# A change to a kernel

A Trainium2 kernel in raw Bass. Each change is traced through the code before it is run; then its result is given, and at the end why.

## The inputs

From the reference program:

~~~python
D_MODEL = 2048
BATCH = 1
SEQ = 512
DEPTH = 2
N_MIXERS = 2
BLOCK = 128
NEG_INF = -1e30
RMS_EPS = 1e-6
FOX_HEAD_DIM = 64
FOX_HEADS = D_MODEL // FOX_HEAD_DIM
FOX_WIDTH = FOX_HEADS * FOX_HEAD_DIM
FOX_IN = 4 * FOX_WIDTH + FOX_HEADS
SWA_HEAD_DIM = 64
SWA_Q_HEADS = D_MODEL // SWA_HEAD_DIM
SWA_KV_HEADS = SWA_Q_HEADS // 8
SWA_GROUP = SWA_Q_HEADS // SWA_KV_HEADS
SWA_WINDOW = 128
SWA_WIDTH = SWA_Q_HEADS * SWA_HEAD_DIM
SWA_KV_WIDTH = SWA_KV_HEADS * SWA_HEAD_DIM
SWA_IN = 2 * SWA_WIDTH + 2 * SWA_KV_WIDTH
ROPE_THETA = 500000.0
ROT_DIM = SWA_HEAD_DIM // 4
N_FOX_LAYERS = (DEPTH + 1) // 2
N_SWA_LAYERS = DEPTH // 2
DEPTH_2 = 1
CHUNK = 64
D_RWKV = D_MODEL // 2
D_HGRN = D_MODEL - D_RWKV
RWKV_HEAD = 64
RWKV_HEADS = D_RWKV // RWKV_HEAD
DECAY_RANK = max(32, int(round(1.8 * D_RWKV ** 0.5 / 32)) * 32)
A_RANK = max(32, int(round(1.8 * D_RWKV ** 0.5 / 32)) * 32)
VRES_RANK = max(32, int(round(1.3 * D_RWKV ** 0.5 / 32)) * 32)
HGRN_EXPAND = 128
def setup_inputs(seed=0):
    out = dict(first_inputs(seed))
    for name, value in second_inputs(seed + 1).items():
        if name != "x":
            out[name + "_2"] = value
    return out
def setup_inputs(seed=0):
    import zlib
    import numpy as np
    out = dict(_drawn_inputs(seed))
    spreads = {}
    factors = {'norm_g': 6.604,
     'swa_sinks': 34.329,
     'final_g': 2.683,
     'w_decay_up_2': 8.0,
     'a0_2': 7.577,
     'a_up_2': 2.82,
     'k_k_2': 45.332,
     'k_a_2': 6.186,
     'ln_x_w_2': 20.57,
     'ln_x_b_2': 47.664,
     'g_norm_w_2': 15.595,
     'ln_b_2': 2.809}
    for name, (base, spread) in spreads.items():
        noise = np.random.default_rng([zlib.crc32(name.encode()), seed]).standard_normal(out[name].shape)
        drawn = base * np.exp(spread * noise) if base else spread * noise
        out[name] = __import__('jax').numpy.asarray(drawn.astype(out[name].dtype))
    for name, factor in factors.items():
        out[name] = (out[name] * factor).astype(out[name].dtype)
    return out
~~~

## The kernel

This version passes the check below. Parts that the changes do not touch are left out, as marked.

~~~python
from contextlib import ExitStack
import numpy as np
import concourse.bass as bass
from concourse import mybir
F32 = mybir.dt.float32
BF16 = mybir.dt.bfloat16
U8 = mybir.dt.uint8
ALU = mybir.AluOpType
ACT = mybir.ActivationFunctionType
AX_X = mybir.AxisListType.X
P = 128
D = 2048
SEQ = 512
# ... lines 14 to 18 left out
GH = N // HD
# ... lines 20 to 22 left out
CH = 128
NCH = SEQ // CH
# ... lines 25 to 39 left out
def at(i, rate, k):
    return k if i is None else i * rate + k
def build(nc, a, out):
    with ExitStack() as ctx:
# ... lines 44 to 63 left out
        class Carve:
            def __init__(self, region, at_=0):
                self.region, self.at = region, at_
            def __call__(self, *shape, dt=F32):
                n = int(np.prod(shape))
                words = n if dt == F32 else (n * 2 + 3) // 4
                v = self.region[:, self.at:self.at + words]
                self.at += words
                assert self.at <= self.region.shape[1], self.at
# ... lines 73 to 83 left out
        taken = [sem("taken0"), sem("taken1")]
# ... lines 85 to 93 left out
        def barrier(name, eng):
            phases[name] += 1
            eng.drain().then_inc(phase_end[name], 1)
            for other, s in phase_end.items():
                if other != name:
                    eng.wait_ge(s, phases[name])
        class Steps:
            def __init__(self, eng, s):
                self.eng, self.s, self.base, self.n, self.i, self.rate = eng, s, 0, 0, None, 0
            def __call__(self, ins):
                self.n += 1
                ins.then_inc(self.s, 1)
                self.eng.wait_ge(self.s, at(self.i, self.rate, self.base + self.n))
            def enter(self, i, rate):
                self.base += self.n
                self.n, self.i, self.rate = 0, i, rate
            def leave(self, rounds):
                assert self.n == self.rate, f"steps per round: {self.n}, not {self.rate}"
                self.base, self.n, self.i = self.base + rounds * self.rate, 0, None
        class Gemm:
            def __init__(self, tally, i=None, jrate=0, urate=0):
                self.t, self.i, self.jr, self.ur, self.u = tally, i, jrate, urate, 0
            def claim(self, eng):
                n = self.t.uses + self.u
                self.u += 1
                eng.wait_ge(taken[n % 2], at(self.i, self.ur // 2, n // 2))
                return banks[n % 2]
            def bank(self, u):
                n = self.t.uses + u
                return banks[n % 2], taken[n % 2]
            def product(self, eng, j):
                eng.wait_ge(gemm_done, at(self.i, self.jr, self.t.jobs + j + 1))
                return self.bank(j)
            def wait_taken(self, eng, u):
                n = self.t.uses + u
                eng.wait_ge(taken[n % 2], at(self.i, self.ur // 2, n // 2 + 1))
            def close(self, rounds, jobs, uses):
                self.t.jobs += jobs * rounds
                self.t.uses += uses * rounds
        class Turns:
            def __init__(self, tally, i=None, rate=0):
                self.t, self.i, self.rate, self.n = tally, i, rate, 0
            def claim(self, eng):
                n = self.n
                self.n += 1
                eng.wait_ge(tr_out[n % 2], at(self.i, self.rate // 2, self.t.turns // 2 + n // 2))
                return banks[6 + n % 2]
            def wait(self, eng, n):
                eng.wait_ge(tr_done, at(self.i, self.rate, self.t.turns + n + 1))
                return banks[6 + n % 2], tr_out[n % 2]
            def wait_out(self, eng, n):
                eng.wait_ge(tr_out[n % 2], at(self.i, self.rate // 2, self.t.turns // 2 + n // 2 + 1))
# ... lines 146 to 148 left out
        class Slots:
            def __init__(self, i=None, rate=0):
                self.i, self.rate, self.n = i, rate, 0
            def wait(self, pe, s):
                k = PE_T.slots + s
                pe.wait_ge(w_full[k % SLOTS], at(self.i, 16 * self.rate // SLOTS, 16 * (k // SLOTS + 1)))
# ... lines 155 to 192 left out
        masks = ws[:, nm.at:nm.at + MASKS * P].bitcast(mybir.dt.int32)
# ... lines 194 to 225 left out
        def norm_out_t(eng, tr, t, dst, par):
            for q in range(4):
                turn = 4 * t + q
                if turn % 2 == par:
                    bank, out_sem = tr.wait(eng, turn)
                    to = chan(dst)[:, 4 * q:4 * q + 4, t * P:(t + 1) * P]
                    frm = bank[:].rearrange("p (k s) -> p k s", k=4)
                    (eng.activation(to, frm, ACT.Copy) if par == 0 else eng.tensor_copy(to, frm)).then_inc(out_sem, 1)
        def norm_out(eng, n, dst, par, tally):
            tr = Turns(tally)
            for t in range(TT):
                norm_out_t(eng, tr, t, dst, par)
# ... lines 238 to 321 left out
        UNITS = GH * TT
        s_done = {m: sem(f"scores_done_{m}") for m in ("fox", "swa")}
        max_ready = {m: sem(f"max_ready_{m}") for m in ("fox", "swa")}
        probs = {m: sem(f"probs_ready_{m}") for m in ("fox", "swa")}
        av_done = {m: sem(f"av_done_{m}") for m in ("fox", "swa")}
        y_ready = {m: sem(f"y_ready_{m}") for m in ("fox", "swa")}
# ... lines 328 to 333 left out
        nmax, rsum, den, rden = ac(UNITS), ac(UNITS), ac(UNITS), ac(UNITS)
        both = ac.at
        kt_, vt, c3g, ones3 = ac(4, N), ac(TT, N), ac(GH, N, dt=BF16), ac(P, dt=BF16)
        ac.at = both
# ... lines 338 to 340 left out
        sinkb, sk8, nsk8, nmax2, esink = ac(FOX_HEADS), ac(GH), ac(GH), ac(UNITS), ac(UNITS)
# ... lines 342 to 346 left out
        TR = {"fox": UNITS + 4, "swa": UNITS + 10}
        def attn_pe(pe, m, ht):
            with pe.Fori(0, GROUPS) as i:
# ... lines 350 to 368 left out
                        mm.then_inc(tr_done, 1)
                    pe.wait_ge(q_in, i + 1)
                    for ct in range(4):
                        bank = tr.claim(pe)
                        for t in range(TT):
                            mm = pe.transpose(bank[:, t * P:(t + 1) * P], qtok[:, t, ct * P:(ct + 1) * P], ident[:])
                        mm.then_inc(tr_done, 1)
                    for n in (4, 5):
                        tr.wait_out(pe, n)
                def scores(u):
# ... lines 379 to 385 stand in the diff
                        pe.matmul(bank[:, 0:nk], ones3, c3g[:, h, 0:nk], start=False, stop=False)
                    wide = P if m == "fox" or b == 0 else 2 * P
# ... lines 388 to 394 stand in the diff
                    mm.then_inc(tr_done, 1)
                obank = {}
                def values(u):
                    h, b = divmod(u, TT)
                    k0, nk = keys(m, b)
                    if b == 0:
                        obank[h] = g.claim(pe)
                    tr.wait_out(pe, T0[m] + u)
                    for kb in range(nk // P):
                        v = vt[:, k0 // P + kb, h * HD:(h + 1) * HD] if m == "fox" else kvtok[:, k0 // P + kb, HD:2 * HD]
                        mm = pe.matmul(obank[h][:, b * HD:(b + 1) * HD], probt[:, u % 2, kb * P:(kb + 1) * P], v,
                                       start=(kb == 0), stop=(kb == nk // P - 1))
                    mm.then_inc(av_done[m], 1)
                for n in range(UNITS + 3):
                    if n < UNITS:
                        scores(n)
                    if 2 <= n < UNITS + 2:
# ... lines 412 to 418 stand in the diff
                        mm = pe.transpose(bank[:, ct * P:(ct + 1) * P], yt[:, t, ct * P:(ct + 1) * P], ident[:])
                    mm.then_inc(tr_done, 1)
                assert g.u == JR[m][1] and tr.n == TR[m]
            g.close(GROUPS, *JR[m]), sl.close(GROUPS), tr.close(TR[m], GROUPS)
# ... lines 423 to 429 stand in the diff
                else:
                    eng.activation(probt[:, u % 2, 0:nk], bank[:, 0:nk], ACT.Copy).then_inc(out_sem, 1)
        def y_out(eng, i, m, tr, dst):
            for t in range(TT):
                if t % 2 == (eng is nc.vector):
                    bank, out_sem = tr.wait(eng, T0[m] + UNITS + t)
                    to = chan(dst)[:, bass.ds(i * 4, 4), t * P:(t + 1) * P]
                    frm = bank[:].rearrange("p (k s) -> p k s", k=4)
                    (eng.tensor_copy(to, frm) if eng is nc.vector else
                     eng.activation(to, frm, ACT.Copy)).then_inc(out_sem, 1)
        def attn_act(act, st, m, dst):
            with act.Fori(0, GROUPS) as i:
# ... lines 442 to 445 left out
                        bank, out_sem = g.product(act, ct)
                        st(act.activation(qz[0:HD, ct, 0, :], bank[0:HD, :], ACT.Copy, scale=0.125))
                        act.activation(qz[HD:P, ct, 1, :], bank[HD:P, :], ACT.Copy, scale=0.125).then_inc(out_sem, 1)
                    for t in range(TT):
                        bank, out_sem = g.product(act, 8 + t)
                        act.activation(vt[:, t, :], bank[:], ACT.Copy).then_inc(out_sem, 1)
                else:
                    for t in range(TT):
                        bank, out_sem = g.product(act, t)
                        act.activation(kvtok[:, t, :], bank[:, 0:P], ACT.Copy).then_inc(out_sem, 1)
# ... lines 456 to 462 stand in the diff
                if m == "swa":
                    bank, out_sem = tr.wait(act, 0)
                    act.activation(kt2[:, 0:2 * P], bank[:, 0:2 * P], ACT.Copy).then_inc(out_sem, 1)
                    for ct in (0, 2):
                        bank, out_sem = tr.wait(act, 2 + ct)
                        st(act.activation(qz[0:HD, ct, 0, :], bank[0:HD, :], ACT.Copy))
                        act.activation(qz[HD:P, ct, 1, :], bank[HD:P, :], ACT.Copy).then_inc(out_sem, 1)
                for n in range(UNITS + 2):
                    if n < UNITS:
                        h, b = divmod(n, TT)
                        nk = keys(m, b)[1]
                        act.wait_ge(max_ready[m], i * UNITS + n + 1)
                        act.wait_ge(tr_done, at(i, TR[m], ACT_T.turns + (T0[m] + n - 2 if n >= 3 else 0)))
                        act.activation(prob[:, n % 3, 0:nk], banks[2 + n % 4][:, 0:nk], ACT.Exp,
                                       bias=(nmax if m == "fox" else nmax2)[:, n:n + 1],
                                       accum_out=rsum[:, n:n + 1]).then_inc(probs[m], 1)
# ... lines 479 to 486 left out
        def attn_dve(dve, st, m, dst):
# ... lines 488 to 491 left out
            with dve.Fori(0, GROUPS) as i:
# ... lines 493 to 519 left out
                        g.wait_taken(dve, j)
                    rope(qtok.rearrange("p t (h d) -> p t h d", h=GH), GH).then_inc(q_in, 1)
                for t in range(TT):
                    bank, out_sem = g.product(dve, JR[m][0] - 4 + t)
                    dve.wait_ge(sig_in[m], i * 4 + t + 1)
                    dve.tensor_tensor(gate[:, t, :], bank[:], gate[:, t, :], ALU.mult).then_inc(out_sem, 1)
                if m == "swa":
                    bank, out_sem = tr.wait(dve, 1)
                    dve.tensor_copy(kt2[:, 2 * P:4 * P], bank[:, 0:2 * P]).then_inc(out_sem, 1)
                    for ct in (1, 3):
                        bank, out_sem = tr.wait(dve, 2 + ct)
# ... lines 531 to 538 stand in the diff
                        st(dve.tensor_tensor(den[:, c], rsum[:, c], esink[:, c], ALU.add))
                    st(dve.reciprocal(rden[:, c], (den if m == "swa" else rsum)[:, c]))
                    bank, out_sem = g.bank(JR[m][0] + h)
                    dve.tensor_tensor(yt[:, :, h * HD:(h + 1) * HD],
                                      bank[:, 0:TT * HD].rearrange("p (t d) -> p t d", t=TT),
                                      rden[:, c].unsqueeze(2).broadcast_to([P, TT, HD]), ALU.mult).then_inc(out_sem, 1)
                for n in range(UNITS + 5):
                    if n < UNITS:
                        h, b = divmod(n, TT)
                        nk = keys(m, b)[1]
                        dve.wait_ge(s_done[m], i * UNITS + n + 1)
# ... lines 550 to 556 left out
                    if 2 <= n < UNITS + 2:
                        attn_turn_out(dve, i, m, tr, n - 2)
                    if n >= 8 and n % 4 == 0:
                        head_out(n // 4 - 2)
                for j in (GH - 2, GH - 1):
                    g.wait_taken(dve, JR[m][0] + j)
                dve.tensor_tensor(yt, yt, gate, ALU.mult).then_inc(y_ready[m], 1)
                y_out(dve, i, m, tr, dst)
            st.leave(GROUPS)
            g.close(GROUPS, *JR[m]), tr.close(TR[m], GROUPS)
        def attn_pool(pool, st, m):
            if m == "fox":
# ... lines 569 to 575 stand in the diff
                pool.dma_start(cos_, a["cos"]).then_inc(rope_in, 16)
# ... lines 577 to 583 stand in the diff
        NH = HALF // HD
        wa_ready, sh_ready = sem("wa_ready"), sem("shifted")
        rw_in, sq_ready, cc_ready = sem("rw_params_in"), sem("kk_squared"), sem("decay_sums_ready")
        ea_in_ready, exps_ready, ea_ready = sem("decay_before_ready"), sem("exps_ready"), sem("decay_before_exp")
        bk_ready, bz_ready, rkr_ready = sem("b_and_k_ready"), sem("bz_and_kz_ready"), sem("rkr_ready")
        zsig, prep_done, round_done = sem("z_sigmoid"), sem("prep_done"), sem("rwkv_round_done")
        ch_done, ch_act, ch_dve = sem("chunk_products"), sem("chunk_out_act"), sem("chunk_out_dve")
        o_sq, o_root, o_ready = sem("o_var_ready"), sem("o_root"), sem("o_ready")
        vsh_ready = sem("v_shifted")
        rc_ = Carve(ws)
        kz, vtm, btm, ktm = rc_(CT, 2, SEQ), rc_(TT, HALF), rc_(TT, HALF), rc_(TT, HALF)
# ... lines 595 to 601 left out
        omka, gexp, bonus = rc_(CT), rc_(CT, NCH), rc_(TT, NH)
        osum, ovar, oroot, orstd = rc_(TT * NH), rc_(TT * NH), rc_(TT * NH), rc_(TT * NH)
        wa_mu = rc_(1)
        shared_at = rc_.at
        lw, cs_, cc, ep, em, ea, asg, kk, sq = [rc_(SEQ) for _ in range(9)]
        rc_.at = shared_at
# ... lines 608 to 610 left out
        rc_.at = shared_at
        w_wa = rc_(KT, P)
        rc2 = Carve(r2, 8 * SEQ)
        ar, bz = rc2(CT, NCH, 2, P), rc2(CT, 2, SEQ)
# ... lines 615 to 627 left out
        def keep_where(dve, to, mask, frm):
            dve.sem_inc(held, 1)
# ... lines 630 to 647 left out
            act.activation(wa[0:RANK, :], wa[0:RANK, :], ACT.Tanh).then_inc(wa_ready, 1)
        ROUNDS = RW // HALF
        RJ, RT_ = (16, 16), 8
        CHUNK = [(f"G{h}", 2 + h % 2, "dve") for h in range(NH)] + [("L", 4, "dve")]
        for lv in range(1, LEVELS):
            CHUNK += [(f"W{lv}", 5, "act")] + [(f"X{lv}", 2, "dve")] * (lv < LEVELS - 1) + [(f"T{lv}", 3, "dve")]
        CHUNK += [("R", 4, "act"), ("U", 5, "dve"), ("O", 2, "act"), ("S", 3, "dve")]
        CN = {"pe": len(CHUNK), "act": sum(e == "act" for *_, e in CHUNK), "dve": sum(e == "dve" for *_, e in CHUNK)}
        CBANK = {name: banks[b] for name, b, _ in CHUNK}
        def ch_count(who, name):
            upto = [x for x, *_ in CHUNK].index(name) + 1
# ... lines 659 to 665 stand in the diff
            with pe.Fori(0, ROUNDS) as i:
                g, tr, sl = Gemm(PE_T, i, *RJ), Turns(PE_T, i, RT_), Slots(i, 8)
# ... lines 668 to 674 stand in the diff
                        mm = pe.transpose(bank[:, t * P:(t + 1) * P], vsh[:, ct, t * P:(t + 1) * P], ident[:])
                    mm.then_inc(tr_done, 1)
                for ct in range(CT):
                    for w in range(2):
                        bank = g.claim(pe)
                        pe.matmul(bank[:], up[:, w, ct * P:(ct + 1) * P], wa, start=True, stop=True).then_inc(gemm_done, 1)
                    pe.wait_ge(sq_ready, i * 2 + ct + 1)
                    bank = g.claim(pe)
                    pe.matmul(bank[:], bones, sq, start=True, stop=True).then_inc(gemm_done, 1)
                    pe.wait_ge(bk_ready, i * 4 + 2 * ct + 2)
                    for x in (bt, kt2_):
                        bank = tr.claim(pe)
                        for t in range(TT):
                            mm = pe.transpose(bank[:, t * P:(t + 1) * P], x[:, t * P:(t + 1) * P], ident[:])
                        mm.then_inc(tr_done, 1)
                    pe.wait_ge(rkr_ready, i * 2 + ct + 1)
                    bank = g.claim(pe)
                    for t in range(TT):
                        mm = pe.matmul(bank[:, 2 * t:2 * t + 2], sq[:, t * P:(t + 1) * P], bones2, start=True, stop=True)
# ... lines 694 to 700 stand in the diff
                        mm = pe.matmul(CBANK[name][:, h * P:(h + 1) * P], lhs[:, h, 0:P], rhs[:, h, :], start=True, stop=True)
                    mm.then_inc(ch_done, 1)
                for c in range(NCH):
                    tk = slice(c * P, (c + 1) * P)
                    ch_wait(pe, "act", i, c, None)
                    ch_wait(pe, "dve", i, c, None)
                    for h in range(NH):
                        if h >= 2:
                            ch_wait(pe, "dve", i, c, f"G{h - 2}")
                        bank = CBANK[f"G{h}"]
                        both_ = ar[:, h // 2, c, :, :].rearrange("p x t -> p (x t)")
                        pe.matmul(bank[:, 0:2 * P], bz[:, h // 2, h % 2, tk], both_, start=True, stop=True)
                        pe.matmul(bank[:, 2 * P:4 * P], kz[:, h // 2, h % 2, tk], both_, start=True,
                                  stop=True).then_inc(ch_done, 1)
# ... lines 715 to 717 left out
                    mm.then_inc(ch_done, 1)
# ... lines 719 to 730 left out
                    mm.then_inc(ch_done, 1)
# ... lines 732 to 736 left out
                    mm.then_inc(ch_done, 1)
# ... lines 738 to 745 left out
                    mm.then_inc(ch_done, 1)
# ... lines 747 to 750 left out
                    mm.then_inc(ch_done, 1)
# ... lines 752 to 754 left out
                    for t in range(TT):
                        mm = pe.transpose(bank[:, t * P:(t + 1) * P], o_tm[:, t, ct * P:(ct + 1) * P], ident[:])
                    mm.then_inc(tr_done, 1)
                assert (g.u, tr.n) == (RJ[1], RT_), (g.u, tr.n)
            g.close(ROUNDS, *RJ), sl.close(ROUNDS), tr.close(RT_, ROUNDS)
        def tok_out(eng, tr, n, to):
            bank, out_sem = tr.wait(eng, n)
            frm = bank[:].rearrange("p (t c) -> p t c", t=TT)
            (eng.tensor_copy(to, frm) if eng is nc.vector else eng.activation(to, frm, ACT.Copy)).then_inc(out_sem, 1)
        def rwkv_act(act, st, dst):
# ... lines 765 to 785 stand in the diff
                    act.activation(asg, bank[:], ACT.Sigmoid, bias=par[:, ct, A0:A0 + 1]).then_inc(out_sem, 1)
                    bank, out_sem = g.product(act, 10 + 4 * ct)
                    act.activation(ep, bank[:], ACT.Sqrt).then_inc(out_sem, 1)
                    act.wait_ge(cc_ready, i * 4 + 2 * ct + 2)
                    act.activation(em, cc, ACT.Exp, scale=-1.0).then_inc(exps_ready, 1)
                    act.activation(gexp[:, ct, :], gexp[:, ct, :], ACT.Exp).then_inc(exps_ready, 1)
                    act.wait_ge(ea_in_ready, i * 2 + ct + 1)
                    act.activation(ea, ea, ACT.Exp).then_inc(exps_ready, 1)
                    act.wait_ge(rkr_ready, i * 2 + ct + 1)
                    act.activation(ep, cc, ACT.Exp).then_inc(exps_ready, 1)
# ... lines 796 to 802 left out
                for c in range(NCH):
                    for lv in range(1, LEVELS):
                        ch_wait(act, "pe", i, c, f"W{lv}")
                        act.activation(wsb.rearrange("p h n -> p (h n)"), CBANK[f"W{lv}"][:], ACT.Copy).then_inc(ch_act, 1)
                    ch_wait(act, "pe", i, c, "R")
                    act.activation(r0s, CBANK["R"][:, 0:HALF], ACT.Copy).then_inc(ch_act, 1)
                    ch_wait(act, "pe", i, c, "O")
                    act.activation(o_tm[:, c, :], CBANK["O"][:, 0:HALF], ACT.Copy).then_inc(ch_act, 1)
# ... lines 811 to 817 left out
        def rwkv_dve(dve, st, dst):
            dve.wait_ge(bones_in, 64)
            for z in (bz, kz):
                st(dve.memset(z[0:HD, :, 1, :], 0.0))
                st(dve.memset(z[HD:P, :, 0, :], 0.0))
            with dve.Fori(0, ROUNDS) as i:
                g, tr = Gemm(DVE_T, i, *RJ), Turns(DVE_T, i, RT_)
                st.enter(i, 67)
                dve.wait_ge(rw_in, i * 64 + 64)
                to = [rsh, rsh, ksh, ksh, vsh, vsh, sz, sz]
                for j in range(8):
# ... lines 829 to 835 stand in the diff
                st(dve.tensor_tensor(sz.rearrange("p c s -> p (c s)"), sz.rearrange("p c s -> p (c s)"),
                                     o_tm.rearrange("p t n -> p (t n)"), ALU.mult))
                tok_out(dve, tr, 1, vtm[:, :, P:2 * P])
                st(dve.tensor_scalar(omka, par[:, :, K_A], -1.0, 1.0, ALU.mult, ALU.add))
                for ct in range(CT):
                    pc = [par[:, ct, x:x + 1] for x in range(10)]
                    g.wait_taken(dve, 8 + 4 * ct)
                    st(dve.tensor_scalar(lw, cs_, -EXP_HALF, None, ALU.mult))
                    st(dve.tensor_tensor_scan(cs_, reset, lw, 0.0, ALU.mult, ALU.add))
                    c3v = cs_.rearrange("p (c t) -> p c t", c=NCH)
                    ccv = cc.rearrange("p (c t) -> p c t", c=NCH)
                    mid = CH // 2 - 1
                    dve.tensor_tensor(ccv, c3v, c3v[:, :, mid:mid + 1].broadcast_to([P, NCH, CH]),
                                      ALU.subtract).then_inc(cc_ready, 1)
                    dve.wait_ge(cc_ready, i * 4 + 2 * ct + 1)
                    st(dve.tensor_copy(gexp[:, ct, NCH - 1:NCH], cc[:, SEQ - 1:SEQ]))
                    dve.tensor_tensor(gexp[:, ct, 0:NCH - 1], ccv[:, 0:NCH - 1, CH - 1], c3v[:, 1:NCH, mid],
# ... lines 853 to 855 left out
                    if ct:
                        dve.wait_ge(gemm_done, at(i, RJ[0], DVE_T.jobs + 12))
# ... lines 858 to 866 left out
                    dve.sem_inc(rkr_ready, 1)
                    dve.wait_ge(exps_ready, i * 8 + 4 * ct + 4)
                    kkv, eav = kk.rearrange("p (c t) -> p c t", c=NCH), ea.rearrange("p (c t) -> p c t", c=NCH)
                    st(dve.scalar_tensor_tensor(ar[:, ct, :, 0, :], kkv, -1.0, eav, ALU.mult, ALU.mult))
                    st(dve.tensor_tensor(ar[:, ct, :, 1, :], rsh[:, ct, :].rearrange("p (c t) -> p c t", c=NCH),
                                         ep.rearrange("p (c t) -> p c t", c=NCH), ALU.mult))
                    st(dve.tensor_tensor(kk, kk, asg, ALU.mult))
                    if ct:
                        dve.wait_ge(bz_ready, i * 8 + 4)
                        dve.wait_ge(tr_done, at(i, RT_, DVE_T.turns + 4))
# ... lines 877 to 883 left out
                    dve.sem_inc(prep_done, 1)
                st(dve.memset(m4, 0.0))
                st(dve.memset(stbd, 0.0))
                dve.sem_inc(prep_done, 1)
                idb = ident[:].unsqueeze(1).broadcast_to([P, NH, P])
                for c in range(NCH):
# ... lines 890 to 895 left out
                    for h in range(NH):
                        ch_wait(dve, "pe", i, c, f"G{h}")
                        keep_where(dve, m4[:, h, :], tril4[:], CBANK[f"G{h}"][:]).then_inc(ch_dve, 1)
# ... lines 899 to 901 left out
                    merge(xx, lmask[:, 0, :], "L").then_inc(ch_dve, 1)
                    for lv in range(1, LEVELS):
                        if lv < LEVELS - 1:
                            ch_wait(dve, "pe", i, c, f"X{lv}")
                            merge(xx, lmask[:, lv, :], f"X{lv}").then_inc(ch_dve, 1)
                        ch_wait(dve, "pe", i, c, f"T{lv}")
                        merge(xt, lmaskt[:, lv, :], f"T{lv}").then_inc(ch_dve, 1)
                    ch_wait(dve, "pe", i, c, "U")
                    dve.tensor_copy(us, CBANK["U"][:, 0:HALF]).then_inc(ch_dve, 1)
# ... lines 911 to 913 left out
                    dve.scalar_tensor_tensor(stbd[:, 1, :], stmp[:, 1, :], gexp[:, 1, c:c + 1], bmask,
                                             ALU.mult, ALU.mult).then_inc(ch_dve, 1)
                ch_wait(dve, "act", i, NCH - 1, "S")
# ... lines 917 to 922 left out
                ch_wait(dve, "pe", i, NCH - 1, "S")
# ... lines 924 to 930 left out
                st(dve.tensor_tensor(tmp, vtm.rearrange("p t (h d) -> p (t h) d", h=NH),
                                     bonus.rearrange("p t h -> p (t h)").unsqueeze(2).broadcast_to(sh), ALU.mult))
                dve.tensor_tensor(o3, o3, tmp, ALU.add).then_inc(o_ready, 1)
                bank, out_sem = tr.wait(dve, 7)
                o_t = chan(dst)[:, bass.ds(i * CT, CT), :]
                dve.tensor_copy(chan(dst)[:, bass.ds(i * CT + 1, 1), :].rearrange("p o s -> p (o s)"), bank[:]).then_inc(out_sem, 1)
                tr.wait_out(dve, 6)
                tr.wait_out(dve, 7)
                dve.tensor_tensor(o_t, o_t, sz, ALU.mult).then_inc(round_done, 1)
            st.leave(ROUNDS)
# ... lines 941 to 947 stand in the diff
                pool.dma_start(up, row("rw_up").rearrange("o p c n -> p (o c) n")).then_inc(rw_in, 16)
                pool.dma_start(gnw, row("gn_w").broadcast_to([P, HALF])).then_inc(rw_in, 16)
                pool.dma_start(gnb, row("gn_b").broadcast_to([P, HALF])).then_inc(rw_in, 16)
        HJ, HT = (10, 10), 4
        hp_in, h_sig, h_qs = sem("hgrn_params_in"), sem("h_sigmoid"), sem("h_q_ready")
        h_lf, h_ln, h_b, h_exp, h_dif = sem("h_log_in"), sem("h_log_out"), sem("h_sums"), sem("h_exps"), sem("h_level_in")
        h_lexp, h_mix, h_att, h_att_out = sem("h_level_exp"), sem("h_mix_ready"), sem("h_att_done"), sem("h_att_out")
        h_kd, h_prod, h_o, h_s = sem("h_kd_ready"), sem("h_products"), sem("h_o_out"), sem("h_state_out")
        h_sq, h_root, h_ready, h_done, h_begin = (sem("h_sq_ready"), sem("h_root"), sem("h_ready"), sem("hgrn_round_done"),
                                                  sem("h_zeroed"))
# ... lines 958 to 960 left out
        mix = [hc(CT, SEQ) for _ in range(2)]
        att = hc(CT, NCH, CH)
        hs_ = hc(CT, P)
        hgl = hc(CT, NCH)
        hpar, lbc = hc(CT, 2), hc(CT, 8)
        hss, hroot, hrstd = hc(TT * CT), hc(TT * CT), hc(TT * CT)
        hreset = hc(SEQ)
        LB, OML, LLB, L1M = 4, 5, 6, 7
        def flat(x):
            return x.rearrange("p c s -> p (c s)")
# ... lines 971 to 977 stand in the diff
                g, tr, sl = Gemm(PE_T, i, *HJ), Turns(PE_T, i, HT), Slots(i, 8)
                weights(pe, g, sl, chan(ht), HALF, by_channel=True)
                weights(pe, g, sl, chan(ht), HALF, by_channel=True)
                weights(pe, g, sl, chan(ht), HALF, by_channel=False)
                weights(pe, g, sl, chan(ht), HALF, by_channel=True)
                pe.wait_ge(h_begin, i + 1)
# ... lines 984 to 990 stand in the diff
                            pe.wait_ge(h_qs, i * 2 + 2)
                        for c in range(NCH):
                            tk = slice(c * P, (c + 1) * P)
                            lhs, rhs = (mix[lv % 2], mix[lv % 2]) if lv < LEVELS else (hk, qs)
                            mm = pe.matmul(banks[2 + n % 2][:, tk], lhs[:, ct, tk], rhs[:, ct, tk], start=True, stop=True)
                        mm.then_inc(h_att, 1)
                pe.wait_ge(h_kd, i * 2 + 2)
                for ct in range(CT):
                    bank = tr.claim(pe)
# ... lines 1000 to 1013 stand in the diff
                        mm = pe.matmul(banks[4][:, cs], att[:, ct, c, :], itm[:, c, cs], start=False, stop=True)
                    mm.then_inc(h_prod, 1)
                    for ct in range(CT):
                        cs = slice(ct * P, (ct + 1) * P)
                        mm = pe.matmul(banks[5][:, cs], kdtm[:, c, cs], itm[:, c, cs], start=True, stop=True)
                    mm.then_inc(h_prod, 1)
                pe.wait_ge(h_ready, i + 1)
                for ct in range(CT):
                    bank = tr.claim(pe)
                    for t in range(TT):
                        mm = pe.transpose(bank[:, t * P:(t + 1) * P], ho[:, t, ct * P:(ct + 1) * P], ident[:])
                    mm.then_inc(tr_done, 1)
                assert (g.u, tr.n) == (HJ[1], HT)
            g.close(ROUNDS, *HJ), sl.close(ROUNDS), tr.close(HT, ROUNDS)
        def hgrn_act(act, st, dst):
# ... lines 1029 to 1035 stand in the diff
                for ct in range(CT):
                    bank, out_sem = g.product(act, 2 + ct)
                    st(act.activation(hk[:, ct, :], bank[:], ACT.Sigmoid, scale=-1.0))
                    act.activation(hf[:, ct, :], bank[:], ACT.Copy).then_inc(out_sem, 1)
                for t in range(TT):
                    bank, out_sem = g.product(act, 4 + t)
                    act.activation(itm[:, t, :], bank[:, 0:HALF], ACT.Copy).then_inc(out_sem, 1)
                act.wait_ge(h_lf, i * 6 + 1)
                act.activation(lbc[:, :, 1], lbc[:, :, 0], ACT.Exp).then_inc(h_ln, 1)
                act.wait_ge(h_lf, i * 6 + 3)
                act.activation(lbc[:, :, LLB], lbc[:, :, LLB], ACT.Ln).then_inc(h_ln, 1)
# ... lines 1047 to 1064 left out
                for c in range(NCH):
                    act.wait_ge(h_prod, i * 8 + 2 * c + 1)
                    act.activation(ho[:, c, :], banks[4][:, 0:HALF], ACT.Copy).then_inc(h_o, 1)
# ... lines 1068 to 1074 left out
        def hgrn_dve(dve, st, dst):
            st(dve.memset(flat(att.rearrange("p c n t -> p c (n t)")), 0.0))
            with dve.Fori(0, ROUNDS) as i:
# ... lines 1078 to 1110 left out
                dve.sem_inc(h_lf, 1)
# ... lines 1112 to 1118 left out
                dve.tensor_tensor(flat(kd).rearrange("p (n t) -> p n t", t=CH), b8[:, :, CH - 1:CH].broadcast_to(
                    [P, CT * NCH, CH]), b8, ALU.subtract).then_inc(h_b, 1)
# ... lines 1121 to 1138 left out
                def level_out(lv):
                    for ct in range(CT):
                        n = CT * lv + ct
                        dve.wait_ge(h_att, i * 16 + n + 1)
                        keep_where(dve, att[:, ct, :, :], lmaskt[:, lv, :].unsqueeze(1).broadcast_to([P, NCH, CH]),
                                            banks[2 + n % 2][:].rearrange("p (n t) -> p n t", n=NCH)).then_inc(h_att_out, 1)
# ... lines 1145 to 1158 left out
                dve.tensor_tensor(flat(kd), flat(kd), flat(hk), ALU.mult).then_inc(h_kd, 1)
                dve.sem_inc(h_kd, 1)
                for ct in range(CT):
                    bank, out_sem = g.bank(8 + ct)
                    dve.wait_ge(h_sig, i * 4 + 2 + ct + 1)
                    dve.scalar_tensor_tensor(hz[:, ct, :], hf[:, ct, :], hpar[:, ct, 1:2], bank[:],
                                             ALU.mult, ALU.mult).then_inc(out_sem, 1)
                tok_out(dve, tr, 1, kdtm[:, :, P:2 * P])
                for c in range(NCH):
                    dve.wait_ge(h_prod, i * 8 + 2 * c + 2)
                    for ct in range(CT):
# ... lines 1170 to 1176 stand in the diff
                dve.tensor_reduce(hss, m3, AX_X, ALU.add).then_inc(h_sq, 1)
                dve.wait_ge(h_root, i + 1)
                st(dve.reciprocal(hrstd, hroot))
                dve.tensor_tensor(h3, h3, hrstd.unsqueeze(2).broadcast_to([P, TT * CT, P]), ALU.mult).then_inc(h_ready, 1)
                bank, out_sem = tr.wait(dve, 3)
                o_t = chan(dst)[:, bass.ds(i * CT + 8, CT), :]
                dve.tensor_copy(chan(dst)[:, bass.ds(i * CT + 9, 1), :].rearrange("p o s -> p (o s)"), bank[:]).then_inc(out_sem, 1)
                tr.wait_out(dve, 2)
                tr.wait_out(dve, 3)
                for j in (8, 9):
                    g.wait_taken(dve, j)
                dve.tensor_tensor(o_t, o_t, hz, ALU.mult).then_inc(h_done, 1)
# ... lines 1189 to 1208 left out
            for t in range(TT):
                st(dve.tensor_scalar(s[:, t, :], s[:, t, :], mv[:, t, 0:1], lrstd[:, t:t + 1], ALU.subtract, ALU.mult))
                st(dve.tensor_tensor(s[:, t, :], s[:, t, :], ln_w, ALU.mult))
                dve.tensor_tensor(s[:, t, :], s[:, t, :], ln_b, ALU.add).then_inc(ln_ready, 1)
        def ln_act(act):
            act.wait_ge(ln_var, TT)
            act.activation(lroot, mv[:, :, 1], ACT.Sqrt, bias=eps[LN_EPS]).then_inc(ln_root, 1)
        block = ctx.enter_context(nc.Block())
        @block.sync
        def _(sp):
# ... lines 1219 to 1224 stand in the diff
                for s in range(SLOTS):
                    sp.wait_ge(w_free, i * SLOTS + (s - 6))
                    sp.dma_start(wring[:, s, :], a["w"][bass.ds(i * SLOTS + s, 1)].rearrange("o p n -> p (o n)")
                                 ).then_inc(w_full[s], 16)
            for t in range(TT):
                sp.wait_ge(ln_ready, t + 1)
                sp.dma_start(out[t * P:(t + 1) * P, :], tok(r1)[:, t, :]).then_inc(ln_out, 16)
            sp.wait_ge(ln_out, 16 * TT)
        CONSTS = 5 * 16
        @block.tensor
# ... lines 1235 to 1380 left out
~~~

## The check

Each version is built for the chip and then run in the instruction-level simulator with its race detector on. The run must end, and the outputs must be finite and agree with the reference within bounds. A version can fail by a data race, a semaphore race, a deadlock, NaN or inf, wrong values, a read of memory that it has not written, or a refusal by the build. The simulator fills memory that was never written with NaN and refuses most reads of bytes that still belong to an earlier tile. The race detector takes semaphore waits and drains, with what follows from them, as order. Queue order serves between TensorE's matmuls and transposes, except in the row-tile case below; on another engine it does not order a compute instruction's write after an earlier compute instruction's read, whatever the distance. It also counts as data races, when nothing orders them, two engines on one PSUM bank and 32-partition quadrant, reads included; two matmuls from different row tiles of one tiling mode into one bank and quadrant; and two Pool instructions in which different Q7 cores both read or both write the same 16 partitions, the cores being counted from each operand's start partition. A wait on an engine's compute instruction covers its earlier compute instructions. Most reads of SBUF or PSUM bytes last written under another tensor's name are refused, padding included.

## Change 1, to the kernel above

~~~diff
--- before.py
+++ after.py
@@ -379,7 +379,7 @@
                     h, b = divmod(u, TT)
                     k0, nk = keys(m, b)
                     bank = banks[2 + u % 4]
-                    pe.wait_ge(probs[m], i * UNITS + max(0, u - 3))
+                    pe.wait_ge(probs[m], 1 + i * UNITS + max(0, u - 3))
                     kv = kt_[:, h // 2, k0:k0 + nk] if m == "fox" else kt2[:, k0:k0 + nk]
                     pe.matmul(bank[:, 0:nk], qz[:, h // 2, h % 2, b * P:(b + 1) * P], kv, start=True, stop=False)
                     if m == "fox":
@@ -388,7 +388,7 @@
                     pe.matmul(bank[:, nk - wide:nk], identb[:], maskb[:, 2 * P - wide:2 * P],
                               start=False, stop=True).then_inc(s_done[m], 1)
                 def turn(u):
-                    pe.wait_ge(probs[m], i * UNITS + u + 1)
+                    pe.wait_ge(probs[m], 1 + i * UNITS + u + 1)
                     bank = tr.claim(pe)
                     for kb in range(keys(m, u % TT)[1] // P):
                         mm = pe.transpose(bank[:, kb * P:(kb + 1) * P], prob[:, u % 3, kb * P:(kb + 1) * P], ident[:])
@@ -412,7 +412,7 @@
                         turn(n - 2)
                     if n >= 3:
                         values(n - 3)
-                pe.wait_ge(y_ready[m], i + 1)
+                pe.wait_ge(y_ready[m], 1 + i + 1)
                 for t in range(TT):
                     bank = tr.claim(pe)
                     for ct in range(4):
@@ -423,7 +423,7 @@
         def attn_turn_out(eng, i, m, tr, u):
             if u % 2 == (eng is nc.vector):
                 bank, out_sem = tr.wait(eng, T0[m] + u)
-                eng.wait_ge(av_done[m], i * UNITS + max(0, u - 1))
+                eng.wait_ge(av_done[m], 1 + i * UNITS + max(0, u - 1))
                 nk = keys(m, u % TT)[1]
                 if eng is nc.vector:
                     eng.tensor_copy(probt[:, u % 2, 0:nk], bank[:, 0:nk]).then_inc(out_sem, 1)
@@ -456,7 +456,7 @@
                     for t in range(TT):
                         bank, out_sem = g.product(act, 4 + t)
                         act.activation(qtok[:, t, :], bank[:], ACT.Copy, scale=0.125).then_inc(out_sem, 1)
-                act.wait_ge(y_ready[m], i)
+                act.wait_ge(y_ready[m], 1 + i)
                 for t in range(TT):
                     bank, _ = g.product(act, JR[m][0] - 4 + t)
                     act.activation(gate[:, t, :], bank[:], ACT.Sigmoid).then_inc(sig_in[m], 1)
@@ -531,8 +531,8 @@
                         st(dve.tensor_copy(qz[0:HD, ct, 0, :], bank[0:HD, :]))
                         dve.tensor_copy(qz[HD:P, ct, 1, :], bank[HD:P, :]).then_inc(out_sem, 1)
                 def head_out(h):
-                    dve.wait_ge(av_done[m], i * UNITS + 4 * h + 4)
-                    dve.wait_ge(probs[m], i * UNITS + 4 * h + 4)
+                    dve.wait_ge(av_done[m], 1 + i * UNITS + 4 * h + 4)
+                    dve.wait_ge(probs[m], 1 + i * UNITS + 4 * h + 4)
                     c = slice(4 * h, 4 * h + 4)
                     if m == "swa":
                         dve.wait_ge(sinks_exp, i * GH + h + 1)
@@ -569,7 +569,7 @@
                 st(pool.memset(ones3, 1.0))
                 st(pool.memset(c3g, 0.0))
                 with pool.Fori(0, GROUPS) as i:
-                    pool.wait_ge(probs[m], i * UNITS)
+                    pool.wait_ge(probs[m], 1 + i * UNITS)
                     pool.dma_start(c3g[0:3, :, :], a["c3"][:, bass.ds(i * (GH * SEQ), GH * SEQ)].rearrange(
                         "c (h s) -> c h s", h=GH)).then_inc(c3_in, 16)
             else:
@@ -577,7 +577,7 @@
                 pool.dma_start(sin_, a["sin"]).then_inc(rope_in, 16)
                 pool.dma_start(sinkb, a["sinks"].broadcast_to([P, FOX_HEADS])).then_inc(rope_in, 16)
                 with pool.Fori(0, GROUPS) as i:
-                    pool.wait_ge(probs[m], i * UNITS)
+                    pool.wait_ge(probs[m], 1 + i * UNITS)
                     pool.dma_start(w_kv, a["w_kv"][bass.ds(i, 1)].rearrange("o p k n -> p (o k) n")
                                    ).then_inc(wkv_in, 16)
         CT = HALF // P
@@ -659,7 +659,7 @@
             return sum(who in ("pe", e) for _, _, e in CHUNK[:upto])
         def ch_wait(eng, who, i, c, name):
             s = {"pe": ch_done, "act": ch_act, "dve": ch_dve}[who]
-            eng.wait_ge(s, at(i, NCH * CN[who], c * CN[who] + (ch_count(who, name) if name else 0)))
+            eng.wait_ge(s, 1 + at(i, NCH * CN[who], c * CN[who] + (ch_count(who, name) if name else 0)))
         def rwkv_pe(pe, ht):
             pe.wait_ge(bones_in, 64)
             pe.wait_ge(wa_ready, 2)
@@ -668,7 +668,7 @@
                 for _ in range(4):
                     weights(pe, g, sl, chan(ht), HALF, by_channel=True)
                 pe.wait_ge(rw_in, i * 64 + 64)
-                pe.wait_ge(vsh_ready, i * 2 + 2)
+                pe.wait_ge(vsh_ready, 1 + i * 2 + 2)
                 for ct in range(CT):
                     bank = tr.claim(pe)
                     for t in range(TT):
@@ -694,7 +694,7 @@
                     mm.then_inc(gemm_done, 1)
                 for n in (4, 5):
                     tr.wait_out(pe, n)
-                pe.wait_ge(prep_done, i * 3 + 3)
+                pe.wait_ge(prep_done, 1 + i * 3 + 3)
                 pe.wait_ge(bz_ready, i * 8 + 8)
                 def four(name, lhs, rhs):
                     for h in range(NH):
@@ -765,21 +765,21 @@
             with act.Fori(0, ROUNDS) as i:
                 g, tr = Gemm(ACT_T, i, *RJ), Turns(ACT_T, i, RT_)
                 st.enter(i, 0)
-                act.wait_ge(round_done, i)
+                act.wait_ge(round_done, 1 + i)
                 for j in range(8):
                     bank, out_sem = g.product(act, j)
-                    act.wait_ge(sh_ready, i * 6 + (0 if j < 2 else j - 1 if j < 5 else 4 if j == 5 else j - 3))
-                    act.wait_ge(vsh_ready, i * 2 + (0 if j < 6 else j - 5))
+                    act.wait_ge(sh_ready, 1 + i * 6 + (0 if j < 2 else j - 1 if j < 5 else 4 if j == 5 else j - 3))
+                    act.wait_ge(vsh_ready, 1 + i * 2 + (0 if j < 6 else j - 5))
                     act.activation(raw[j % 2][:, 1:SEQ + 1], bank[:], ACT.Copy).then_inc(out_sem, 1)
                     if j == 5:
                         tok_out(act, tr, 0, vtm[:, :, 0:P]) if False else None
-                act.wait_ge(sh_ready, i * 6 + 6)
+                act.wait_ge(sh_ready, 1 + i * 6 + 6)
                 act.activation(o_tm.rearrange("p t n -> p (t n)"), sz.rearrange("p c s -> p (c s)"),
                                ACT.Sigmoid).then_inc(zsig, 1)
                 act.wait_ge(rw_in, i * 64 + 64)
                 tok_out(act, tr, 0, vtm[:, :, 0:P])
                 for ct in range(CT):
-                    act.wait_ge(prep_done, i * 3 + ct)
+                    act.wait_ge(prep_done, 1 + i * 3 + ct)
                     bank, out_sem = g.product(act, 8 + 4 * ct)
                     act.activation(cs_, bank[:], ACT.Sigmoid, bias=par[:, ct, W0:W0 + 1]).then_inc(out_sem, 1)
                     bank, out_sem = g.product(act, 9 + 4 * ct)
@@ -829,7 +829,7 @@
                     g.wait_taken(dve, j)
                     if j:
                         dve.wait_ge(vsh_ready if 5 <= j <= 6 else sh_ready,
-                                    i * 2 + j - 4 if 5 <= j <= 6 else i * 6 + (j if j < 5 else j - 2))
+                                    1 + (i * 2 + j - 4 if 5 <= j <= 6 else i * 6 + (j if j < 5 else j - 2)))
                     shift(dve, st, raw[j % 2], par[:, j % 2, j // 2:j // 2 + 1], to[j][:, j % 2, :]).then_inc(
                         vsh_ready if j // 2 == 2 else sh_ready, 1)
                 dve.wait_ge(zsig, i + 1)
@@ -941,7 +941,7 @@
             g.close(ROUNDS, *RJ), tr.close(RT_, ROUNDS)
         def rwkv_pool(pool):
             with pool.Fori(0, ROUNDS) as i:
-                pool.wait_ge(round_done, i)
+                pool.wait_ge(round_done, 1 + i)
                 def row(name):
                     return a[name][bass.ds(i, 1)]
                 pool.dma_start(par, row("rw_par").rearrange("o p c n -> p (o c) n")).then_inc(rw_in, 16)
@@ -971,7 +971,7 @@
         def hgrn_pool(pool):
             pool.dma_start(hreset, a["reset"]).then_inc(hp_in, 16)
             with pool.Fori(0, ROUNDS) as i:
-                pool.wait_ge(h_done, i)
+                pool.wait_ge(h_done, 1 + i)
                 pool.dma_start(hpar, a["hg_par"][bass.ds(i, 1)].rearrange("o p c n -> p (o c) n")).then_inc(hp_in, 16)
         def hgrn_pe(pe, ht):
             with pe.Fori(0, ROUNDS) as i:
@@ -984,7 +984,7 @@
                 for lv in range(LEVELS + 1):
                     for ct in range(CT):
                         n = CT * lv + ct
-                        pe.wait_ge(h_att_out, i * 16 + max(0, n - 1))
+                        pe.wait_ge(h_att_out, 1 + i * 16 + max(0, n - 1))
                         if lv < LEVELS:
                             pe.wait_ge(h_mix, i * 14 + 2 * lv + 2)
                         else:
@@ -1000,14 +1000,14 @@
                     for t in range(TT):
                         mm = pe.transpose(bank[:, t * P:(t + 1) * P], kd[:, ct, t * P:(t + 1) * P], ident[:])
                     mm.then_inc(tr_done, 1)
-                pe.wait_ge(h_att_out, i * 16 + 16)
+                pe.wait_ge(h_att_out, 1 + i * 16 + 16)
                 for j in (6, 7):
                     g.wait_taken(pe, j)
                 for n in range(2):
                     tr.wait_out(pe, n)
                 for c in range(NCH):
-                    pe.wait_ge(h_s, i * NCH + c)
-                    pe.wait_ge(h_o, i * NCH + c)
+                    pe.wait_ge(h_s, 1 + i * NCH + c)
+                    pe.wait_ge(h_o, 1 + i * NCH + c)
                     for ct in range(CT):
                         cs = slice(ct * P, (ct + 1) * P)
                         pe.matmul(banks[4][:, cs], qe[:, ct, c * P:(c + 1) * P], hs_[:, ct, :], start=True, stop=False)
@@ -1029,7 +1029,7 @@
             with act.Fori(0, ROUNDS) as i:
                 g, tr = Gemm(ACT_T, i, *HJ), Turns(ACT_T, i, HT)
                 st.enter(i, 4)
-                act.wait_ge(h_done, i)
+                act.wait_ge(h_done, 1 + i)
                 for ct in range(CT):
                     bank, _ = g.product(act, ct)
                     act.activation(qs[:, ct, :], bank[:], ACT.Sigmoid).then_inc(h_sig, 1)
@@ -1170,7 +1170,7 @@
                         ins = dve.scalar_tensor_tensor(hs_[:, ct, :], hs_[:, ct, :], hgl[:, ct, c:c + 1],
                                                        banks[5][:, ct * P:(ct + 1) * P], ALU.mult, ALU.add)
                         ins.then_inc(h_s, 1) if ct else st(ins)
-                dve.wait_ge(h_o, i * NCH + NCH)
+                dve.wait_ge(h_o, 1 + i * NCH + NCH)
                 h3 = ho.rearrange("p t (h d) -> p (t h) d", h=CT)
                 m3 = flat(mix[0]).rearrange("p (x d) -> p x d", d=P)
                 st(dve.tensor_tensor(m3, h3, h3, ALU.mult))
@@ -1219,6 +1219,9 @@
             for to, frm in ((ident[:], "ident"), (identb[:], "identb"), (maskb[:], "maskb"), (masks, "masks"),
                             (small[:, 12:16], "eps")):
                 sp.dma_start(to, a[frm]).then_inc(consts_in, 16)
+            for s in [*taken, *probs.values(), *y_ready.values(), *av_done.values(), sh_ready, vsh_ready, prep_done,
+                      round_done, h_done, h_att_out, h_s, h_o, ch_done, ch_act, ch_dve]:
+                sp.sem_inc(s, 1)
             for s in range(SLOTS):
                 sp.dma_start(wring[:, s, :], a["w"][s]).then_inc(w_full[s], 16)
             with sp.Fori(1, ALL_SLOTS // SLOTS) as i:
~~~

### Trace

1. The hunks, in order.
- `scores` and `turn` (PE): `probs[m]` waits gain 1.
- PE before the y transposes: `y_ready[m]` wait gains 1.
- `attn_turn_out`: `av_done[m]` wait gains 1.
- `attn_act`: `y_ready[m]` wait gains 1.
- `head_out` (DVE): `av_done[m]` and `probs[m]` waits gain 1.
- `attn_pool`: `probs[m]` gains 1 in both branches.
- `ch_wait`: all of `ch_done`, `ch_act`, `ch_dve` gain 1.
- `rwkv_pe`: `vsh_ready` and `prep_done` gain 1.
- `rwkv_act`: `round_done`, `sh_ready`, `vsh_ready`, `prep_done` gain 1.
- `rwkv_dve`: the shift wait on `vsh_ready`/`sh_ready` gains 1.
- `rwkv_pool`, `hgrn_pool`, `hgrn_act`: `round_done` or `h_done` gains 1.
- `hgrn_pe`: `h_att_out`, `h_s`, `h_o` gain 1. `hgrn_dve`: `h_o` gains 1.
- SP: after the constant DMAs, one `sp.sem_inc(s, 1)` for each of `*taken, *probs.values(), ...`, 19 or more semaphores, before the first `wring` DMAs. No buffer, bank or shape changes.

2. Order of the new increments. SP executes the `sem_inc` lines, then issues `sp.dma_start(wring[:, s, :], ...)` with `w_full[s]`. Could a real increment of `probs["fox"]` come before SP's? The first ACT exp needs scores, scores need projections, and those need PE's `pe.wait_ge(w_full[k % SLOTS], ...16 * (k // SLOTS + 1))`. A weight DMA can complete only after SP issued it, hence after the sequencer passed the increments. So on the attention path SP's increment is always the first one. This closes for semaphores whose producers lie downstream of weights.

3. `probs`. With `i`=0, `turn(0)` waits for 1+0+0+1 = 2: SP's 1 plus exp 0. `scores(0)` waits for 1 and `scores(4)` for 1+1 = 2, i.e. exp 0 done, as before. The middle trip `scores(8)` waits for 1+5 = 6, exps 0 to 4. Pool waits for 1 at `i`=0, which SP supplies, and `i * UNITS + 1` later. The `head_out(h)` wait is 1+4h+4. All of these equal the old condition plus the single credit.

4. `av_done` and `y_ready`. `attn_turn_out(u=3)` waits for 1+2 = 3: values 0 and 1 plus the credit, the old condition. ACT's `y_ready` wait is 1 at `i`=0 and 2 at `i`=1, the latter needing the first real increment. PE's is 2 at `i`=0, again one real increment. These close by the same arithmetic.

5. Chunk semaphores. `ch_wait` adds 1 outside `at(...)`, so with `i`=0, c=0 and no name the wait is 1, from SP. For `G0` on `ch_done` it is 2, one real product. In a later trip it is 1 + i*NCH*CN + count. All three semaphores have the credit, so they balance.

6. `sh_ready`, `vsh_ready`, `round_done`, `prep_done`. DVE at j=1 waits for 1+1 = 2 on `sh_ready`: one shift done. At j=5 it waits for 1+0+1 = 2 on `vsh_ready`, one v shift. ACT at j=7 waits for 1+4 = 5 on `sh_ready`, and 1+2 = 3 on `vsh_ready`. PE waits for 1+i*2+2. `prep_done` is waited at 1+3 by PE, with two channel increments and one after the memsets. Balanced.

7. `h_att_out`, `h_s`, `h_o`, `h_done`. PE with n=2 waits for 1+1 = 2; the end wait is 17 after 16 real increments. `h_s` with c=1 waits for 2, one real. DVE's last `h_o` wait is 1+NCH. Balanced. Whether the omitted lines contain further waits on these semaphores is not shown, and nothing rests on it.

8. `taken`. The SP list begins with `*taken`, so `taken[0]` and `taken[1]` each start at 1. Which waits read them? `Gemm.claim`: `eng.wait_ge(taken[n % 2], at(self.i, self.ur // 2, n // 2))`, and `Gemm.wait_taken`: `... n // 2 + 1)`. No hunk touches either, and neither has a `1 +`. Did the old value already contain a spare credit? In the old code use 0 waits for 0, use 2 waits for 1 and use 4 waits for 2, which is exactly one release per earlier use of the bank. There was no slack.

9. First trips with the new values, tally 0. Claim n=0: bank 0, wait 0. Claim n=1: bank 1, wait 0. Claim n=2: bank 0, `taken[0] >= 1`, met by SP's credit alone. PE then writes `banks[0]` with product 2 although this wait has not counted the release of product 0. Claim n=4 waits for 2, met by the release of use 0, while product 2 is unread. In a later trip the extra credit is still present: use n always gets by with the release of n-4 instead of n-2.

10. Does another wait hold PE back? `Slots.wait` waits for `w_full`, a DMA into `wring`; it follows a free slot, not this PSUM bank's evacuation. In `rwkv_pe` the four `weights(...)` calls follow each other with no printed wait on a reader between them, and `hgrn_pe` has the same shape. On the other side, `g.product(act, j)` waits only for `gemm_done`, which permits the read but does not hold back the next writer. The body of `weights` is left out; the printed `claim` is the protocol guarding the bank.

11. Consequence for memory. The matmul of use 4 and the ACTIVATE read of use 2 touch the same bank and the same quadrants with no order. The Trainium skill's PSUM page states that a TensorE write against an engine's read in one bank and quadrant at once is a collision that hardware neither arbitrates nor stalls. The detector counts it as a data race.

12. `wait_taken` weakens in the same way. DVE's shift at j=0 calls `g.wait_taken(dve, 0)`, with tally base even, expecting n//2+1 releases; the credit replaces the last. So DVE reads `raw[0]` while ACT's `act.activation(raw[j % 2][:, 1:SEQ + 1], ...)` may be unfinished, an SBUF race. `head_out` likewise has bank reads guarded separately by `av_done`, but the final `for j in (GH - 2, GH - 1)` waits no longer prove that `yt` is written.

13. Could it be reported as a semaphore race first? Releases of `taken[k]` come from both ACT and DVE, kept in sequence by PE's claims. With two uses of a bank outstanding, their releases can become unordered, so that fault is possible. It requires two readers on different engines, whereas the bank overwrite is present from the third projection product of the fox attention onward. A hang does not follow: every wait on `taken` is easier to meet than before.

14. Forecast: the shifted semaphores balance, but `taken` is credited without a shift in `claim` and `wait_taken`. From the third projection product of the fox attention on, PE may overwrite a bank whose reader is unordered with it. That exists on every schedule in the detector's sense and comes before wrong values or the possible release race. The expected first failure is a data race on PSUM bank 0.

Verdict before the run: it fails with a data race (chance of passing: 3 in 100).

### Result

The version failed with a semaphore race.

~~~text
SemaphoreRace: DVE (I-5516) waits for semaphore $111 taken0 >= 1, which can be met by SP (I-57) (incremented it to 1) and also by DVE (I-5514) (incremented it to 2): on hardware the wait may pass after either.
~~~

## Trying a fix

Steps 8 and 12 found it: `taken` gets SP's credit, but `claim` and `wait_taken` keep old counts. DVE's `taken0 >= 1` (I-5516) is `wait_taken` for use 0; SP (I-57) meets it without DVE's release (I-5514), which reaches 2. Both waits need one more, keeping the credit.

~~~diff
--- before.py
+++ after.py
@@ -117,5 +117,5 @@
                 n = self.t.uses + self.u
                 self.u += 1
-                eng.wait_ge(taken[n % 2], at(self.i, self.ur // 2, n // 2))
+                eng.wait_ge(taken[n % 2], 1 + at(self.i, self.ur // 2, n // 2))
                 return banks[n % 2]
             def bank(self, u):
@@ -127,5 +127,5 @@
             def wait_taken(self, eng, u):
                 n = self.t.uses + u
-                eng.wait_ge(taken[n % 2], at(self.i, self.ur // 2, n // 2 + 1))
+                eng.wait_ge(taken[n % 2], 1 + at(self.i, self.ur // 2, n // 2 + 1))
             def close(self, rounds, jobs, uses):
                 self.t.jobs += jobs * rounds
~~~

The first claim of each bank now waits for SP's credit, so every release follows that credit; use 2 needs 2, and `wait_taken` for use 0 needs 2, as before plus one. SP credits before it issues weights, so no cycle appears. The remaining risk is an unshifted wait on a credited semaphore in left-out lines, which this first failure could have hidden. The printed waits all balance, so a pass is likely. Chance of passing: 88 in 100.

The patched version passed the check.

The pass confirms that both shifts balance and that no left-out wait on `taken` or on another credited semaphore fails the check. It was not run on a chip, and no run tested either edit alone. "is `wait_taken` for use 0" is likely only: the call site is left out. The patch cures the fault: each bank's releases are counted again, and the whole change stays.

## Why change 1 failed

By the checker's rule, an uncounted increment that could meet the wait in place of a counted one is safe only if ordered after the wait or after the counted increments. The reader's release was ordered after neither, since the first claim waited for 0. Before the change, releases alone moved `taken`. A chip would be exposed (not run): the Trainium skill's PSUM page says collisions are neither arbitrated nor stalled; its VectorE page says DVE's read after its own write needs a semaphore.

The trace in hindsight. Steps 8 and 9 found the unshifted credit and counted it correctly. Step 13 went wrong: "It requires two readers on different engines". It looked for rival releases among ACT and DVE and never counted SP's own `sp.sem_inc(s, 1)` as a rival.

Step 2 took SP's increment to be ordered first because SP issues the weight DMAs after it. The message shows that this does not order DVE's release (I-5514) or its wait (I-5516) after SP's increment of `taken0`. The printed shifted waits that come first on the other semaphores, `ch_done` apart, need no such argument: they wait for SP's credit themselves, and so does the first claim in the patched version. For `ch_done` no printed wait is for the credit alone, but before its first chunk product PE waits for the credits of `ch_act` and `ch_dve`, which SP gives after that of `ch_done`.

Step 14 ranked the bank overwrite first without asking what the checker sees at the wait itself, which comes before the access it guards. Step 9 had already written "met by SP's credit alone", which sets SP's increment against the release that should meet the same value.

Step 7's "nothing rests on it" is too strong: the forecast of a failure does not rest on the left-out waits, but its "Balanced" does, since one unshifted wait there would be the same fault. The bank overwrite and the weakened `wait_taken` order of steps 9 and 12 are genuine hazards that no run reported as data races; the patched version has neither, because both waits gain 1.

To carry over. When a change gives a semaphore a starting increment, list every wait on it, helper methods included. A wait left at its old value can be met by the credit as well as by the real release, and where nothing orders the two, that is a semaphore race at the wait before it is a data race behind it.
